# A change to a kernel

A Trainium2 kernel in raw Bass. Each change is traced through the code before it is run; then its result is given, and at the end why.

## The inputs

From the reference program:

~~~python
D_MODEL = 1024
BATCH = 1
SEQ = 256
DEPTH = 2
N_A_LAYERS = DEPTH // 2
N_B_LAYERS = DEPTH - N_A_LAYERS
LRU_WIDTH = 1280
LRU_BLOCK = 256
LRU_HEADS = LRU_WIDTH // LRU_BLOCK
CONV_WIDTH = 4
LRU_C = 8.0
N_HEADS = 8
N_KV_HEADS = 4
HEAD_DIM = 128
KV_GROUP = N_HEADS // N_KV_HEADS
MOBA_BLOCK = 256
MOBA_TOPK = 3
Q_CHUNK = 16
REL_BUCKETS = 32
REL_MAX_DIST = 128
D_FF = -(-8 * D_MODEL // (3 * 256)) * 256
RMS_EPS = 1e-6
NEG_INF = -1e30
DEPTH_2 = 1
GRID_W = 64
NORM_EPS = 1e-6
RWKV_HEADS = 8
RWKV_HEAD = 64
RWKV_W = RWKV_HEADS * RWKV_HEAD
DECAY_LORA = 64
ICLR_LORA = 64
GATE_LORA = 128
VRES_LORA = 32
RWKV_LN_EPS = 64e-5
N_DIR = 2
RWKV_COLS = 3 * RWKV_W + N_DIR * DECAY_LORA + N_DIR * ICLR_LORA + GATE_LORA
POOL_WINDOWS = (2, 4, 8, 16)
POOL_GROUPS = len(POOL_WINDOWS)
POOL_GROUP_W = 128
POOL_W = POOL_GROUPS * POOL_GROUP_W
ATT_HEADS = 8
ATT_KV_HEADS = 2
ATT_GROUP = ATT_HEADS // ATT_KV_HEADS
ATT_HEAD = 64
ATT_W = ATT_HEADS * ATT_HEAD
ROPE_THETA = 10000.0
def setup_inputs(seed=0):
    out = dict(first_inputs(seed))
    for name, value in second_inputs(seed + 1).items():
        if name != "x":
            out[name + "_2"] = value
    return out
def setup_inputs(seed=0):
    import zlib
    import numpy as np
    out = dict(_drawn_inputs(seed))
    spreads = {}
    factors = {'norm_mix': 5.992,
     'norm_ffn': 4.035,
     'lru_b_gates': 8.0,
     'kv_mod_b': 5.261,
     'kv_norm': 8.0,
     'rel_bias': 3.622,
     'rwkv_w2_2': 4.364,
     'rwkv_k_k_2': 3.687,
     'rwkv_ln_w_2': 3.194,
     'rwkv_ln_b_2': 7.976,
     'q_norm_2': 8.0,
     'k_norm_2': 8.0,
     'norm_ffn_2': 2.979}
    for name, (base, spread) in spreads.items():
        noise = np.random.default_rng([zlib.crc32(name.encode()), seed]).standard_normal(out[name].shape)
        drawn = base * np.exp(spread * noise) if base else spread * noise
        out[name] = __import__('jax').numpy.asarray(drawn.astype(out[name].dtype))
    for name, factor in factors.items():
        out[name] = (out[name] * factor).astype(out[name].dtype)
    return out
~~~

## The kernel

This version passes the check below. Parts that the changes do not touch are left out, as marked.

~~~python
import contextlib
import itertools
import math
import numpy as np
import concourse.bass as bass
from concourse import mybir
F32 = mybir.dt.float32
ALU = mybir.AluOpType
ACT = mybir.ActivationFunctionType
AX = mybir.AxisListType.X
P = 128
T = 256
# ... lines 13 to 23 left out
RW = 512
KR = RW // P
RWKV_COLS, POOL_W, ATT_COLS = 1920, 512, 768
WINDOWS = (2, 4, 8, 16)
EXPERTS, CAP = 16, 32
EPS = 1e-6
LN_EPS = 64e-5
# ... lines 31 to 37 stand in the diff
AT_NORM, AT_SCORES, AT_KEYS = 20, 4, 4
N_EARLY = 6
QW = D // 4
NORM_MIX0, NORM_FFN0, NORM_KV, NORM_FFN1, NORM_FINAL, NORM_MIX2, NORM_FFN2, NORM_OUT = range(8)
def columns():
    early = [
        ("c", KD), ("mod_b", 112), ("norm_mix0", KD), ("norm_mix1", KD), ("norm_ffn0", KD), ("norm_ffn1", KD),
        ("kv_norm", KD), ("final_norm", KD), ("conv_w", 4 * KL), ("conv_b", KL), ("b_gates", 2 * KL),
        ("lambda", KL), ("eps", 1), ("ln_eps", 1), ("zero", 1), ("one", 1), ("ident", P), ("ones", P),
    ]
    late = [
        ("norm_mix_2", KD), ("shift_prev", 15), ("shift_next", 15), ("w0", 2 * KR),
        ("a0", 2 * KR), ("k_k", KR), ("k_a", KR), ("r_k", KR), ("ln_w", KR), ("ln_b", KR), ("pool_scale", KR),
        ("q_norm", 1), ("k_norm", 1), ("norm_ffn_2", KD), ("norm_final", KD), ("rel_bias", HEADS),
# ... lines 52 to 58 stand in the diff
        out[name] = (at, n)
        at += n
    return out, at, sum(n for _, n in early)
COLS, NCOLS, EARLY_COLS = columns()
NTILES = (112 * KD + 20 * KD + LRU_HEADS * 8 + KD * KL + 2 * (2 * KF * KD + KD * KF) + 2 * KV_HEADS * KD + HEADS * KD
          + KD * HEADS + 25 * KD + 24 * KD + 24 * KR + KD * KD + EXPERTS * 3 * KD * KD)
# ... lines 65 to 69 left out
def tiles(ap, n):
    return ap.rearrange("p (a b) -> p a b", b=n)
def steps(gen, n):
    for _ in range(n):
        next(gen)
class Arena:
    def __init__(self, t, n, at=0):
        self.t, self.n, self.at = t, n, at
    def take(self, n):
        a = self.t[:, self.at:self.at + n]
        self.at += n
        assert self.at <= self.n, (self.at, self.n)
        return a
class Links:
    def __init__(self, e, sem):
        self.e, self.sem, self.n = e, sem, 0
    def __call__(self, ins):
        ins.then_inc(self.sem, 1)
        self.n += 1
    def wait(self):
        self.e.wait_ge(self.sem, self.n)
class Filler:
    def __init__(self, gen, left):
        self.gen, self.left = gen, left
    def __call__(self, n):
        for _ in range(min(n, self.left)):
            next(self.gen)
# ... lines 97 to 103 stand in the diff
ROUTE_PE = {"sum": 0, "aff": 2, "place": 3}
ROUTE_V = {"max": 0, "aff": 2, "affT": 3, "place": 4, "placeT": 5, "select": 6}
class Signals:
    def __init__(self, nc, ctx):
        def sem(name):
            return ctx.enter_context(nc.semaphore(name))
        self.consts, self.late, self.x_in, self.bias_out, self.stored, self.freed = [sem(n) for n in (
            "consts", "late", "x_in", "bias_out", "stored", "freed")]
        self.bias_in = [sem(f"bias_in{j}") for j in range(NT)]
        self.filled = [sem(f"filled{j}") for j in range(SLOTS)]
        self.ahead = [sem(f"ahead{j}") for j in range(AHEAD)]
        self.v_link, self.a_link, self.g_link, self.zeroed = [sem(n) for n in ("v_link", "a_link", "g_link", "zeroed")]
        self.col, self.col_out = sem("col"), sem("col_out")
        (self.x_flip, self.xT, self.square, self.square_v, self.sumsq, self.root, self.normed, self.h, self.res, self.tanh_c, self.silu,
         self.mod_sum, self.mod_row, self.mod_flip, self.mod) = [sem(n) for n in (
            "x_flip", "xT", "square", "square_v", "sumsq", "root", "normed", "h", "res", "tanh_c", "silu",
            "mod_sum", "mod_row", "mod_flip", "mod")]
        (self.ln_lambda, self.decay_consts, self.conv, self.gelu_in, self.gelu_tanh, self.gelu,
         self.gate_r, self.gate_exp, self.gate_i, self.gate_sig, self.gated_x, self.decay, self.decay_sq, self.one_less,
         self.mult, self.lru_z) = [sem(n) for n in (
            "ln_lambda", "decay_consts", "conv", "gelu_in", "gelu_tanh", "gelu",
            "gate_r", "gate_exp", "gate_i", "gate_sig", "gated_x", "decay", "decay_sq", "one_less", "mult", "lru_z")]
        self.ffn_gate, self.ffn_up, self.ffn_tanh, self.ffn_hid = [sem(n) for n in ("ffn_gate", "ffn_up", "ffn_tanh", "ffn_hid")]
        (self.rel, self.rel_row, self.v_out, self.score, self.biased, self.row_max, self.prob, self.scaled, self.p_flip, self.pT,
         self.o_sum, self.o_out) = [sem(n) for n in (
            "rel", "rel_row", "v_out", "score", "biased", "row_max", "prob", "scaled", "p_flip", "pT", "o_sum", "o_out")]
        (self.shifted, self.wg_tanh, self.lora_in, self.fill_sum, self.fill_out, self.branch_sum, self.branch_out) = [sem(n) for n in (
            "shifted", "wg_tanh", "lora_in", "fill_sum", "fill_out", "branch_sum", "branch_out")]
        (self.kk_sq, self.v_flip, self.v_tok, self.kk_sum, self.kk_max, self.kk_root, self.lora, self.lora_tanh, self.w_sig,
# ... lines 133 to 140 stand in the diff
            "mean_sum", "y_sq", "var_sum", "bonus_in", "bonus_sum", "bonus", "ln_root", "g_sum", "rwkv_out")]
        (self.qk_pe, self.qk_v, self.qk_a, self.pooled, self.pool_sum, self.yb, self.merged) = [sem(n) for n in (
            "qk_pe", "qk_v", "qk_a", "pooled", "pool_sum", "yb", "merged")]
        (self.h_flip, self.h_tok, self.route_pe, self.route_v, self.route_exp, self.x_sum, self.x_even, self.x_odd) = [sem(n) for n in (
            "h_flip", "h_tok", "route_pe", "route_v", "route_exp", "x_sum", "x_even", "x_odd")]
        (self.g4, self.e_gate, self.g_flip, self.comb, self.e_tanh, self.e_up, self.e_act, self.e_hid, self.e_flip, self.e_hidT, self.e_down,
         self.e_y, self.e_mix) = [sem(n) for n in (
            "g4", "e_gate", "g_flip", "comb", "e_tanh", "e_up", "e_act", "e_hid", "e_flip", "e_hidT", "e_down", "e_y", "e_mix")]
        self.out_flip, self.out_even, self.out_odd = [sem(n) for n in ("out_flip", "out_even", "out_odd")]
class Unit:
    def __init__(self, arena):
        self.QR = [arena.take(2 * NT * P) for _ in range(2)]
        self.BT = [arena.take(T) for _ in range(2)]
        self.CT = [arena.take(T) for _ in range(2)]
        self.BCtok = arena.take(4 * P)
# ... lines 156 to 162 stand in the diff
        def sbuf(name, n):
            return ctx.enter_context(nc.sbuf_tensor(name, [P, n], F32))
        self.ring = sbuf("weight_ring", SLOTS * TPC * P)
# ... lines 166 to 173 left out
        self.rstd = sbuf("rstd", T)
        n = (nc.sbuf_bytes_remaining // 4 - 64) if not callable(nc.sbuf_bytes_remaining) else nc.sbuf_bytes_remaining() // 4 - 64
        self.n = n
# ... lines 177 to 183 stand in the diff
        self.xpad = tiles(a.take(KL * (T + 3)), T + 3)
        self.xc, self.rg, self.ig, self.aa = [a.take(KL * T) for _ in range(4)]
        self.gs = [a.take(T) for _ in range(2)]
        self.cvec = a.take(4 * KL)
        a = Arena(area, n)
        self.hid = tiles(a.take(KF * T), T)
# ... lines 190 to 202 left out
        a.at = KR * T
        self.raw = a.take(15 * T)
        TW = T + 2
        self.stage = [area[:, n - (2 - j) * TW:n - (1 - j) * TW] for j in range(2)]
        self.mid = a.take(15)
        raw = self.raw
        self.rT, self.kT_, self.vT = raw[:, 0:KR * T], raw[:, KR * T:2 * KR * T], raw[:, 2 * KR * T:3 * KR * T]
# ... lines 210 to 216 stand in the diff
        self.f2 = [a.take(NT * (P + 1)) for _ in range(2)]
        self.ym, self.y2, self.bo = [a.take(T) for _ in range(3)]
        self.att_ = a.take(6 * T)
        self.att = tiles(self.att_, T)
        self.PW = PW = 16 + T
        self.zb = tiles(a.take(4 * PW), PW)
# ... lines 223 to 247 left out
        self.affT, self.wk, self.mk, self.ps_ = [a.take(T)[0:EXPERTS, :] for _ in range(4)]
# ... lines 249 to 256 left out
    def col(self, name, j=0, n=1):
        a = COLS[name][0] + j
        return self.pk[:, a:a + n]
# ... lines 260 to 265 left out
    def tile(self, name, k, col, n=1):
# ... lines 267 to 285 left out
def tensor_program(e, m, s, feed):
    B, hT, ident = m.B, m.hT, m.ident
    blocks_done = itertools.count()
    def mm(out, lhsT, rhs, start, stop):
        return e.matmul(out, lhsT, rhs, start=start, stop=stop, skip_group_check=True)
    def fed(out, lhsT, rhs, start, stop):
        feed.pass_on(mm(out, lhsT, rhs, start, stop))
    def flip(out, in_):
        n = in_.shape[0]
        return e.transpose(out, in_, ident[0:n, 0:n])
    def mod_blocks(*blocks):
        ends = []
        def rows_to_columns():
# ... lines 299 to 304 left out
            flip(B[7][:, 3 * P:4 * P], m.mod_rows[:, 3 * P:4 * P]).then_inc(s.mod_flip, 1)
# ... lines 306 to 380 left out
    for hh in range(LRU_HEADS):
# ... lines 382 to 405 left out
    def ffn(layer, norm_in, h_at, norm_out, fill):
        for f in range(KF):
            for half, (name, sem) in enumerate((("gate", s.ffn_gate), ("up", s.ffn_up))):
# ... lines 409 to 414 left out
                for k in range(KD):
# ... lines 416 to 420 left out
                    else:
                        mm(out, w, hT[:, k, :], False, True).then_inc(sem, 1)
# ... lines 423 to 542 left out
    def background2():
        for br, src in enumerate((m.yaT, m.ybT)):
            for n in range(KD):
# ... lines 546 to 550 left out
                for k in range(KR):
                    if n == 0:
                        if br == 0:
                            e.wait_ge(s.rwkv_out, KR)
# ... lines 555 to 562 left out
    fill = Filler(itertools.chain(background(), background2()), (10 + N_EARLY) * KD)
    def tile_of(c, d):
        return c if d == 0 else 1 - c
    def prepare(ct, un):
# ... lines 567 to 576 left out
        mm(B[6][:, 0:T], m.blk, m.sq, True, True).then_inc(s.kk_sum, 1)
        yield
        for d in range(2):
            lo = 64 * d
# ... lines 581 to 586 left out
            mm(B[6][:, T:2 * T], m.col("a2", ct * P, P)[lo:lo + 64, :], m.ad[lo:lo + 64, :], True, True).then_inc(s.lora, 1)
# ... lines 588 to 594 left out
        for j, src in enumerate((un.BT, un.CT)):
            for d in range(2):
                c = tile_of(0, d)
                out = flip(B[6][:, (2 * j + d) * P:(2 * j + d + 1) * P], src[d][:, c * P:(c + 1) * P])
        out.then_inc(s.bc_flip, 1)
    def gram(bank, un, left, c, hh, sem):
        for d in range(2):
            t = tile_of(c, d)
# ... lines 603 to 608 stand in the diff
                if c:
                    e.wait_ge(s.masked_c, 4 * ct + hh + 1)
                elif ct:
                    e.wait_ge(s.rwkv_out, ct)
# ... lines 613 to 615 left out
        for c in range(2):
# ... lines 617 to 622 left out
            for d in range(2):
                t = tile_of(c, d)
                out = B[4][:, d * P:(d + 1) * P]
                if c:
                    mm(out, un.QR[d][:, 2 * t * P:(2 * t + 1) * P], m.sbd[d], True, False)
                for hh in range(2):
                    ins = mm(out[:, 64 * hh:64 * hh + 64], m.LCb[c][:, (2 * d + hh) * P:(2 * d + hh + 1) * P],
                             un.vs[:, t * P + 64 * hh:t * P + 64 * hh + 64], not c, True)
# ... lines 631 to 641 stand in the diff
            if c == 0:
                e.wait_ge(s.bc_tok, ct + 1)
                for d in range(2):
                    t = tile_of(c, d)
                    out = B[4 + d][:, 0:P]
                    mm(out, un.Btok[:, d * P:(d + 1) * P], m.Ub[:, d * P:(d + 1) * P], True, False)
                    mm(out, un.Ctok[:, d * P:(d + 1) * P], un.vs[:, t * P:(t + 1) * P], False, True).then_inc(s.s_sum, 1)
# ... lines 649 to 663 left out
        mm(B[4][:, 0:T], m.blk, m.yaT[:, ct * T:(ct + 1) * T], True, True).then_inc(s.mean_sum, 1)
        yield
        e.wait_ge(s.y_sq, ct + 1)
        mm(B[4][:, 0:T], m.blk, m.y2, True, True).then_inc(s.var_sum, 1)
        e.wait_ge(s.bonus_in, ct + 1)
        mm(B[5][:, 0:T], m.blk, m.bo, True, True).then_inc(s.bonus_sum, 1)
# ... lines 670 to 674 left out
    def invert(ct, un, others):
        slot, ended = itertools.count(1), object()
        def between():
            if next(slot) % EVERY == 0:
                fill(1)
            while others and next(others[0], ended) is ended:
# ... lines 681 to 720 stand in the diff
    for _ in prepare(0, m.units[0]):
        fill(FIRST)
    tail = iter(())
    for ct in range(KR):
        ahead = prepare(ct + 1, m.units[(ct + 1) % 2]) if ct + 1 < KR else iter(())
        invert(ct, m.units[ct % 2], [tail, ahead])
        tail = finish(ct, m.units[ct % 2])
    for _ in tail:
        fill(LAST)
# ... lines 730 to 737 stand in the diff
        ins = mm(B[n // 2][:, n % 2 * T:(n % 2 + 1) * T], m.blk, m.asq[:, n * T:(n + 1) * T], True, True)
        if n % 2 or n == 4:
            ins.then_inc(s.qk_pe, 1)
# ... lines 741 to 749 left out
    e.wait_ge(s.bc_tok, KR)
    for j in range(NT):
        ins = flip(B[6][:, j * P:(j + 1) * P], m.att[:, 5, j * P:(j + 1) * P])
    ins.then_inc(s.qk_pe, 1)
    def scores2(i):
# ... lines 755 to 757 left out
        else:
            e.wait_ge(s.qk_v, QK_V["keys"])
# ... lines 760 to 767 left out
    def values2(i):
        hd, j = items[i]
        g, lo = hd // 4, 64 * (hd % 2)
# ... lines 771 to 823 left out
    e.wait_ge(s.yb, KR)
# ... lines 825 to 830 left out
        ins = flip(B[4][0:EXPERTS, j * P:(j + 1) * P], m.aff[:, j * EXPERTS:(j + 1) * EXPERTS])
# ... lines 832 to 834 left out
        ins = flip(B[4][:, j * EXPERTS:(j + 1) * EXPERTS], m.ps_[:, j * P:(j + 1) * P])
# ... lines 836 to 851 left out
    e.wait_ge(s.zeroed, ZEROED["experts"])
# ... lines 853 to 897 left out
def scalar_program(e, m, s, dram):
    B, hT, xT = m.B, m.hT, m.xT
    link = Links(e, s.a_link)
    blocks_done = itertools.count()
    def act(out, in_, f, **kw):
        return e.activation(out, in_, f, **kw)
    def mod_blocks(*blocks):
        ends = []
        def rows_to_columns():
# ... lines 907 to 910 left out
            act(m.mod_rows[:, :], (B[4] if i % 2 else B[6])[:, :], ACT.Copy).then_inc(s.mod_row, 1)
# ... lines 912 to 923 left out
    def root(norm):
        e.wait_ge(s.sumsq, norm + 1)
        act(m.rstd[:, :], B[5][:, 0:T], ACT.Sqrt, scale=1.0 / D, bias=m.col("eps")).then_inc(s.root, 1)
    def shift(dst, at, vec):
        for k in range(KD):
            e.wait_ge(s.normed, at + k + 1)
# ... lines 930 to 937 left out
    act(m.silu_c[:, :], m.col("c", 0, KD), ACT.Tanh, scale=0.5).then_inc(s.tanh_c, 1)
# ... lines 939 to 948 left out
    for n in range(2 * KL):
        steps(early, share(n, 2 * KL, 2))
        e.wait_ge(s.col, COL["lru_in"] + n + 1)
        if n < KL:
            act(m.xpad[:, n, 3:3 + T], B[n % 4][:, 0:T], ACT.Copy).then_inc(s.col_out, 1)
        else:
            j = n - KL
            act(m.y_br[:, j * T:(j + 1) * T], B[n % 4][:, 0:T], ACT.Copy).then_inc(s.col_out, 1)
            e.wait_ge(s.gelu_in, j + 1)
            act(m.gs[j % 2], m.gs[j % 2], ACT.Tanh, scale=math.sqrt(2.0 / math.pi)).then_inc(s.gelu_tanh, 1)
    e.dma_start(m.pk[:, EARLY_COLS:NCOLS], dram["packed"][:, EARLY_COLS:NCOLS]).then_inc(s.late, 16)
    later = mod_blocks(3, 4, 6, 5)
    for hh in range(LRU_HEADS):
        steps(later, 1)
        for n in range(2):
# ... lines 964 to 966 left out
            act(rg, rg, ACT.Exp, scale=-1.0).then_inc(s.gate_exp, 1)
        for n in range(2):
# ... lines 969 to 972 left out
            act(m.ig[:, c * T:(c + 1) * T], B[2 + n][:, 0:T], ACT.Tanh, scale=0.5, bias=m.cvec[:, 2 * KL + c:2 * KL + c + 1]).then_inc(s.gate_i, 1)
        e.wait_ge(s.gate_sig, hh + 1)
        for c in (2 * hh, 2 * hh + 1):
# ... lines 976 to 978 left out
            act(m.rg[:, o], m.rg[:, o], ACT.Tanh, scale=m.cvec[:, KL + c:KL + c + 1]).then_inc(s.decay, 1)
    e.wait_ge(s.one_less, LRU_HEADS)
    act(m.rg, m.rg, ACT.Sqrt, scale=0.25).then_inc(s.mult, 1)
    steps(later, 2 * KD - LRU_HEADS)
    squares(NORM_FFN0)
    def ffn(layer, norm_in, at, norm_out, fill):
        root(norm_in)
        shift(hT, at, m.mods(layer, 3))
        for f in range(KF):
# ... lines 988 to 990 left out
            act(m.sig[f % 2], B[2 * (f % 2)][:, 0:T], ACT.Tanh, scale=0.5).then_inc(s.ffn_tanh, 1)
# ... lines 992 to 995 left out
    act(m.brow, B[4][0:HEADS, :], ACT.Copy).then_inc(s.rel_row, 1)
# ... lines 997 to 1005 left out
    for n in range(KV_HEADS):
        e.wait_ge(s.col, COL["k"] + n + 1)
        act(m.KT[:, n, :], B[n][:, 0:T], ACT.Copy).then_inc(s.col_out, 1)
    e.wait_ge(s.col, COL["v"] + 1)
    act(m.VV[:, 0, :], B[4][:, :], ACT.Copy).then_inc(s.col_out, 1)
    for n in range(HEADS):
        e.wait_ge(s.col, COL["q"] + n + 1)
        act(m.QT[:, n, :], B[n % 4][:, 0:T], ACT.Copy).then_inc(s.col_out, 1)
    items = [(hd, j) for hd in range(HEADS) for j in range(NT)]
    n_items = len(items)
    for i in range(n_items + 3):
# ... lines 1017 to 1021 left out
        if 0 <= i - 2 < n_items:
# ... lines 1023 to 1026 left out
            act(m.ptb[(i - 2) % NBUF][:, 0:(j + 1) * P], B[2 + i % 2][:, 0:(j + 1) * P], ACT.Copy).then_inc(s.pT, 1)
# ... lines 1028 to 1036 left out
    for n in range(15):
        e.wait_ge(s.col, COL["in2"] + n + 1)
        if n < 2:
            e.wait_ge(s.zeroed, ZEROED["stage"])
        else:
            e.wait_ge(s.shifted, n - 1)
        act(m.stage[n % 2][:, 1:T + 1], B[n % 4][:, 0:T], ACT.Copy).then_inc(s.col_out, 1)
    e.wait_ge(s.shifted, 15)
    act(m.wd, m.wd, ACT.Tanh).then_inc(s.wg_tanh, 1)
    act(m.gd, m.gd, ACT.Tanh, scale=0.5).then_inc(s.wg_tanh, 1)
    def background():
        for i in range(34):
# ... lines 1049 to 1052 left out
            if i < 6:
                act(m.att[:, i, :], ps, ACT.Copy).then_inc(s.fill_out, 1)
            elif i < 10:
                if i == 6:
                    e.wait_ge(s.zeroed, ZEROED["pool_in"])
                act(m.zb[:, i - 6, 8:8 + T], ps, ACT.Copy).then_inc(s.fill_out, 1)
            else:
                act(m.gates[i - 10], ps, ACT.Tanh, scale=0.5).then_inc(s.fill_out, 1)
            yield
    fill = Filler(itertools.chain(background(), itertools.repeat(None)), (10 + N_EARLY) * KD)
    def prepare(ct, un):
# ... lines 1064 to 1068 left out
        act(un.vs, B[6][:, 0:T], ACT.Copy).then_inc(s.v_tok, 1)
# ... lines 1070 to 1073 left out
        for d in range(2):
# ... lines 1075 to 1079 left out
            act(m.a_, B[6][:, T:2 * T], ACT.Tanh, scale=0.5, bias=m.half0[:, (2 + d) * KR + ct:(2 + d) * KR + ct + 1]).then_inc(s.lora_tanh, 1)
            yield
            e.wait_ge(s.w_sig, 2 * ct + d + 1)
            act(m.w_, m.w_, ACT.Exp, scale=-math.exp(-0.5)).then_inc(s.w_exp, 1)
# ... lines 1084 to 1088 left out
        act(un.BCtok, B[6][:, :], ACT.Copy).then_inc(s.bc_tok, 1)
    def finish(ct, un):
        for _ in range(10):
            yield
        e.wait_ge(s.var_sum, ct + 1)
        act(m.rstd[:, :], B[4][:, 0:T], ACT.Sqrt, scale=1.0 / 64, bias=m.col("ln_eps")).then_inc(s.ln_root, 1)
        yield
        yield
    def invert(ct, un, others):
        slot, ended = itertools.count(1), object()
        def between():
            if next(slot) % EVERY == 0:
# ... lines 1101 to 1120 stand in the diff
    for _ in prepare(0, m.units[0]):
        fill(FIRST)
    tail = iter(())
    for ct in range(KR):
        ahead = prepare(ct + 1, m.units[(ct + 1) % 2]) if ct + 1 < KR else iter(())
        invert(ct, m.units[ct % 2], [tail, ahead])
        tail = finish(ct, m.units[ct % 2])
    for _ in tail:
        fill(LAST)
    fill(fill.left)
    fill.left = (24 - N_EARLY) * KD + 2 * KD * KR
# ... lines 1132 to 1135 left out
    act(y, y, ACT.Exp, scale=-0.5).then_inc(s.qk_a, 1)
# ... lines 1137 to 1140 left out
    act(m.vtok, B[6][:, 0:T], ACT.Copy).then_inc(s.qk_a, 1)
    for i in range(n_items + 3):
        if i < n_items:
# ... lines 1144 to 1146 left out
            if i % 2 == 0 and i < 2 * KR:
                g = i // 2
                e.wait_ge(s.pool_sum, g + 1)
                act(m.ybT[:, g * T:(g + 1) * T], B[6][:, 0:T], ACT.Copy, scale=m.col("pool_scale", g)).then_inc(s.yb, 1)
            fill(AT_SCORES)
        if 0 <= i - 2 < n_items:
# ... lines 1153 to 1155 left out
            act(m.ptb2[(i - 2) % NBUF], B[2 + i % 2][:, 0:T], ACT.Copy).then_inc(s.pT, 1)
# ... lines 1157 to 1164 left out
    for j in range(NT):
        for q in range(2):
            e.wait_ge(s.h_flip, 2 * j + q + 1)
            act(m.htok[:, j, q * 512:(q + 1) * 512], B[2 * j + q][:, :], ACT.Copy).then_inc(s.h_tok, 1)
# ... lines 1169 to 1172 left out
    for k in range(1, KD, 2):
        e.wait_ge(s.x_sum, k + 1)
        act(m.xall[:, k * 512:(k + 1) * 512], B[k % 4][:, :], ACT.Copy).then_inc(s.x_odd, 1)
    for x in range(EXPERTS):
# ... lines 1177 to 1179 left out
        act(m.comb, B[2][:, 0:T], ACT.Copy).then_inc(s.comb, 1)
# ... lines 1181 to 1183 left out
        act(m.act_, B[0][:, 0:QW], ACT.Tanh, scale=0.5).then_inc(s.e_tanh, 1)
# ... lines 1185 to 1190 left out
    for j in range(NT):
        e.wait_ge(s.out_flip, 2 * j + 1)
        act(res[:, j, 0:512], B[2 * j][:, :], ACT.Copy).then_inc(s.out_even, 1)
def vector_program(e, m, s):
    B, hT, xT = m.B, m.hT, m.xT
# ... lines 1196 to 1198 left out
    col = m.col
    def tt(out, a, b, op):
        return e.tensor_tensor(out, a, b, op)
    def ts(out, a, s1, s2, op0, op1=None):
        return e.tensor_scalar(out, a, s1, s2, op0, op1) if s2 is not None else e.tensor_scalar(out, a, s1, None, op0)
# ... lines 1204 to 1232 left out
    def normalise(dst, g, sem):
        for k in range(KD):
            stt(dst[:, k, :], xT[:, k, :], g[:, k:k + 1], m.rstd[:, :], ALU.mult, ALU.mult).then_inc(sem, 1)
# ... lines 1236 to 1245 left out
    e.tensor_copy(tiles(m.silu32[:, :], 32), m.silu_c[:, :].unsqueeze(2).to_broadcast([P, KD, 32])).then_inc(s.silu, 1)
# ... lines 1247 to 1250 left out
    ts(m.cvec[:, 0:KL], m.cvec[:, 0:KL], -8.0, None, ALU.mult).then_inc(s.decay_consts, 1)
# ... lines 1252 to 1260 left out
    e.wait_ge(s.zeroed, ZEROED["pad"])
# ... lines 1262 to 1278 left out
    for hh in range(LRU_HEADS):
        o = slice(2 * hh * T, (2 * hh + 2) * T)
        steps(later, 1)
        for n in range(2):
            c = 2 * hh + n
            e.wait_ge(s.col, COL["gate"] + 4 * hh + n + 1)
            ts(m.rg[:, c * T:(c + 1) * T], B[n][:, 0:T], col("b_gates", c), -80.0, ALU.add, ALU.max).then_inc(s.gate_r, 1)
# ... lines 1286 to 1328 left out
    for i in range(n_items + 3):
# ... lines 1330 to 1341 left out
        if 0 <= i - 2 < n_items:
# ... lines 1343 to 1347 left out
            ts(pb, pb, st[:, 2:3], None, ALU.mult).then_inc(s.scaled, 1)
# ... lines 1349 to 1379 left out
    ts(m.gd, m.gd, 0.5, 0.5, ALU.mult, ALU.add).then_inc(s.lora_in, 1)
# ... lines 1381 to 1396 left out
                    tt(m.mg[:, n, :], m.mg[:, n, :], m.part[n % 2], ALU.add).then_inc(s.branch_out, 1)
                yield
    fill = Filler(background2(), (10 + N_EARLY) * KD)
# ... lines 1400 to 1406 stand in the diff
        return ap.rearrange("p (d h n) -> p d h n", d=2, h=2)
    def prepare(ct, un):
        sl = slice(ct * T, (ct + 1) * T)
# ... lines 1410 to 1418 left out
        ts(sq, B[6][:, 0:T], 1e-24, None, ALU.max).then_inc(s.kk_max, 1)
# ... lines 1420 to 1424 left out
        for d in range(2):
# ... lines 1426 to 1428 left out
            ts(w_, w_, 0.5, 0.5, ALU.mult, ALU.add).then_inc(s.w_sig, 1)
# ... lines 1430 to 1472 left out
    def finish(ct, un):
        sl = slice(ct * T, (ct + 1) * T)
        for c in range(2):
            for hh in range(2):
                both = B[4 + hh][:, :].rearrange("p (d c n) -> p d c n", d=2, c=2)
                e.wait_ge(s.gram_c, 4 * ct + 2 * c + hh + 1)
                tt(v4(m.LCb[c])[:, :, hh, :], both[:, :, 0, :], strict, ALU.mult)
                tt(v4(m.MCb[c])[:, :, hh, :], both[:, :, 1, :], incl, ALU.mult).then_inc(s.masked_c, 1)
            yield
        for c in range(2):
            e.wait_ge(s.r_sum, 2 * ct + c + 1)
            e.tensor_copy(m.Rb, B[4][:, 0:2 * P]).then_inc(s.r_out, 1)
            yield
            e.wait_ge(s.u_sum, 2 * ct + c + 1)
            ts(m.Ub, B[5][:, 0:2 * P], -1.0, None, ALU.mult).then_inc(s.u_out, 1)
            yield
            if c == 0:
                for d in range(2):
                    e.wait_ge(s.s_sum, 2 * ct + d + 1)
                    stt(m.sbd[d], B[4 + d][:, 0:P], un.psc[d], m.blk, ALU.mult, ALU.mult).then_inc(s.state, 1)
# ... lines 1493 to 1504 left out
        stt(bo, un.ksum, col("r_k", ct), m.rT[:, sl], ALU.mult, ALU.mult).then_inc(s.bonus_in, 1)
# ... lines 1506 to 1525 left out
    def invert(ct, un, others):
        slot, ended = itertools.count(1), object()
        def between():
            if next(slot) % EVERY == 0:
                fill(1)
# ... lines 1531 to 1556 stand in the diff
        fill(FIRST)
    tail = iter(())
    for ct in range(KR):
        ahead = prepare(ct + 1, m.units[(ct + 1) % 2]) if ct + 1 < KR else iter(())
        invert(ct, m.units[ct % 2], [tail, ahead])
        tail = finish(ct, m.units[ct % 2])
    for _ in tail:
        fill(LAST)
    fill(fill.left)
    fill.left = (24 - N_EARLY) * KD + 2 * KD * KR
# ... lines 1567 to 1572 left out
    for j in range(3):
        c0, c1 = 2 * j * T, min(2 * j + 2, 5) * T
        e.wait_ge(s.qk_pe, QK_PE["sum"] + j + 1)
        ts(z[:, c0:c1], B[j][:, 0:c1 - c0], 1.0 / 64, EPS, ALU.mult, ALU.add).then_inc(s.qk_v, 1)
# ... lines 1577 to 1597 left out
    e.wait_ge(s.zeroed, ZEROED["keys"])
# ... lines 1599 to 1605 left out
    for i in range(n_items + 3):
# ... lines 1607 to 1614 left out
        if 0 <= i - 2 < n_items:
# ... lines 1616 to 1619 left out
            ts(pb, pb, st[:, 2:3], None, ALU.mult).then_inc(s.scaled, 1)
            fill(AT_KEYS)
        if 0 <= i - 3 < n_items:
            hd, j = items[i - 3]
            lo, at = 64 * (hd % 2), hd // 2 * T + j * P
            e.wait_ge(s.o_sum, n_items + i - 2)
            e.tensor_copy(m.ycT[lo:lo + 64, at:at + P], B[4 + (i - 3) % 2][lo:lo + 64, 0:P]).then_inc(s.o_out, 1)
# ... lines 1627 to 1636 left out
    for j in range(NT):
# ... lines 1638 to 1641 left out
        ts(st[:, 1:2], st[:, 0:1], -1.0, None, ALU.mult).then_inc(s.route_v, 1)
# ... lines 1643 to 1647 left out
        ins = ts(af, af, st[:, 3:4], None, ALU.mult)
# ... lines 1649 to 1655 left out
    for _ in range(CAP // 8):
# ... lines 1657 to 1667 left out
    ts(m.ps_, m.ps_, -1.0, None, ALU.add).then_inc(s.route_v, 1)
# ... lines 1669 to 1679 left out
        ins = tt(gselv[:, j], selv[:, j], av, ALU.mult)
# ... lines 1681 to 1720 left out
def pool_program(e, m, s):
    link = Links(e, s.g_link)
    col = m.col
    def tt(out, a, b, op):
        return e.tensor_tensor(out, a, b, op)
    e.wait_ge(s.xT, KD)
    e.memset(m.xpad[:, :, 0:3], 0.0).then_inc(s.zeroed, 1)
# ... lines 1728 to 1737 left out
    for hh in range(LRU_HEADS):
# ... lines 1739 to 1742 left out
    e.wait_ge(s.res, 4 * KD)
    for j in range(2):
        e.memset(m.stage[j], 0.0).then_inc(s.zeroed, 1)
# ... lines 1746 to 1766 stand in the diff
            e.memset(m.kz[g][hh], 0.0).then_inc(s.zeroed, 1)
    e.memset(m.s1, 0.0).then_inc(s.zeroed, 1)
    e.memset(m.s2, 0.0).then_inc(s.zeroed, 1)
    e.wait_ge(s.zeroed, ZEROED["pool"])
    PW = m.PW
    for g, w in enumerate(WINDOWS):
# ... lines 1773 to 1780 left out
        lo = w // 2
        link(tt(m.pooled[:, g, :], cur[:, 8 - lo:8 - lo + T], col("inv_cnt", g * T, T), ALU.mult))
        link.wait()
        tt(m.pooled[:, g, :], m.pooled[:, g, :], m.zb[:, g, 8:8 + T], ALU.subtract).then_inc(s.pooled, 1)
    e.wait_ge(s.x_even, 4)
    e.wait_ge(s.x_odd, 4)
    e.memset(m.zeros, 0.0).then_inc(s.zeroed, 1)
# ... lines 1788 to 1801 left out
def build(nc, dram):
    with contextlib.ExitStack() as ctx:
# ... lines 1804 to 1807 left out
        def _(e):
            sync_program(e, m, s, dram)
        @block.tensor
        def _(e):
# ... lines 1812 to 1815 left out
        def _(e):
            vector_program(e, m, s)
        @block.scalar
        def _(e):
            scalar_program(e, m, s, dram)
        @block.gpsimd
        def _(e):
# ... lines 1823 to 1831 left out
def constants():
    c = {}
    p = np.arange(P)
    eye = np.eye(P, dtype=np.float32)
    c["ident"], c["ones"] = eye, np.ones((P, P), np.float32)
    c["blk"] = (p[:, None] // 64 == p[None, :] // 64).astype(np.float32)
    c["pair"] = eye[p ^ 1]
    c["half"] = eye[p ^ 64]
    c["eps"], c["ln_eps"] = np.full((P, 1), EPS, np.float32), np.full((P, 1), LN_EPS, np.float32)
# ... lines 1841 to 1849 stand in the diff
    j = (p % 64) // 2
    c["cos"] = np.cos(ang)[:, j].T.astype(np.float32)
    c["sin"] = (np.sin(ang)[:, j].T * np.where(p % 2 == 0, -1.0, 1.0)[:, None]).astype(np.float32)
    rows = []
    for w in WINDOWS:
        lo, hi = w // 2, w - w // 2 - 1
# ... lines 1856 to 1866 left out
    def put(name, a, at=0):
        s = COLS[name][0] + at
        pk[:a.shape[0], s:s + a.shape[1]] = a
    def vec(name, v, at=0):
# ... lines 1871 to 1930 left out
~~~

## The check

Each version is built for the chip and then run in the instruction-level simulator with its race detector on. The run must end, and the outputs must be finite and agree with the reference within bounds. A version can fail by a data race, a semaphore race, a deadlock, NaN or inf, wrong values, a read of memory that it has not written, or a refusal by the build. The simulator fills memory that was never written with NaN and refuses most reads of bytes that still belong to an earlier tile. The race detector takes semaphore waits and drains, with what follows from them, as order. Queue order serves between TensorE's matmuls and transposes, except in the row-tile case below; on another engine it does not order a compute instruction's write after an earlier compute instruction's read, whatever the distance. It also counts as data races, when nothing orders them, two engines on one PSUM bank and 32-partition quadrant, reads included; two matmuls from different row tiles of one tiling mode into one bank and quadrant; and two Pool instructions in which different Q7 cores both read or both write the same 16 partitions, the cores being counted from each operand's start partition. A wait on an engine's compute instruction covers its earlier compute instructions. Most reads of SBUF or PSUM bytes last written under another tensor's name are refused, padding included.

## Change 1, to the kernel above

~~~diff
--- before.py
+++ after.py
@@ -31,7 +31,8 @@
 SLOTS = 6
 TPC = 16
 AHEAD = 8
-LEVELS = 7
+LEVELS = 6
+HALF = P // 2
 NBUF = 4
 FIRST, LAST = 3, 2
 START, EVERY = 6, 3
@@ -52,7 +53,7 @@
         ("w2", RW), ("a2", RW), ("g2", RW), ("pool_w", 4 * P), ("router", KD * EXPERTS),
         ("iota", CAP), ("blk", P), ("pair", P), ("half", P),
         ("cos", T), ("sin", T), ("inv_cnt", 4 * T), ("onehot", 2 * T),
-        ("strict", 2 * P), ("incl", 2 * P), ("level", LEVELS * P),
+        ("strict", 2 * P), ("incl", 2 * P), ("level", LEVELS * HALF), ("eye", HALF),
     ]
     at, out = 0, {}
     for name, n in early + late:
@@ -97,7 +98,7 @@
             self.left -= 1
 COL = {"lru_in": 0, "gate": 20, "k": 40, "v": 44, "q": 46, "in2": 54, "merge": 69}
 COL_OUT = {"lru_in": 0, "k": 20, "v": 24, "q": 25, "in2": 33}
-ZEROED = {"pad": 1, "stage": 3, "pool_in": 4, "scan": 6, "keys": 10, "pool": 12, "experts": 13}
+ZEROED = {"pad": 1, "stage": 3, "pool_in": 4, "scan": 6, "inverse": 8, "keys": 12, "pool": 14, "experts": 15}
 QK_V = {"sq": 0, "var": 5, "normed": 9, "rotated": 9, "roped": 15, "keys": 16}
 QK_PE = {"sum": 0, "rot": 3, "half": 8, "v": 9}
 QK_A = {"rsqrt": 1, "v": 2}
@@ -133,8 +134,8 @@
          self.w_exp, self.prepared, self.bc_flip, self.bc_tok) = [sem(n) for n in (
             "kk_sq", "v_flip", "v_tok", "kk_sum", "kk_max", "kk_root", "lora", "lora_tanh", "w_sig",
             "w_exp", "prepared", "bc_flip", "bc_tok")]
-        (self.gram_b, self.masked_b, self.level_b, self.xt, self.bx_sum, self.bx, self.xbx_sum, self.xt_flip, self.xt_back) = [sem(n) for n in (
-            "gram_b", "masked_b", "level_b", "xt", "bx_sum", "bx", "xbx_sum", "xt_flip", "xt_back")]
+        (self.gram_b, self.masked_b, self.corner, self.level_b, self.xt, self.xf, self.bx_sum, self.bx, self.xbx_sum, self.xt_flip, self.xt_back) = [sem(n) for n in (
+            "gram_b", "masked_b", "corner", "level_b", "xt", "xf", "bx_sum", "bx", "xbx_sum", "xt_flip", "xt_back")]
         (self.gram_c, self.masked_c, self.r_sum, self.r_out, self.u_sum, self.u_out, self.s_sum, self.state, self.y_sum, self.y_out,
          self.mean_sum, self.y_sq, self.var_sum, self.bonus_in, self.bonus_sum, self.bonus, self.ln_root, self.g_sum, self.rwkv_out) = [sem(n) for n in (
             "gram_c", "masked_c", "r_sum", "r_out", "u_sum", "u_out", "s_sum", "state", "y_sum", "y_out",
@@ -156,7 +157,7 @@
         self.Btok, self.Ctok = self.BCtok[:, 0:2 * P], self.BCtok[:, 2 * P:4 * P]
         self.psc = [arena.take(1) for _ in range(2)]
         self.ksum, self.vs = arena.take(T), arena.take(T)
-        self.XT = [arena.take(4 * P) for _ in range(2)]
+        self.XF = arena.take(8 * P)
         self.MB = [arena.take(4 * P) for _ in range(2)]
 class Memory:
     def __init__(self, nc, ctx):
@@ -177,7 +178,7 @@
         self.area = area = sbuf("arena", n)
         self.B = [ctx.enter_context(nc.psum_tensor(f"bank{b}", [P, 512], F32)) for b in range(8)]
         self.xT, self.hT = tiles(self.xT_[:, :], T), tiles(self.hT_[:, :], T)
-        self.ident, self.ones, self.blk = self.col("ident", 0, P), self.col("ones", 0, P), self.col("blk", 0, P)
+        self.ident, self.ones, self.blk, self.eye = self.col("ident", 0, P), self.col("ones", 0, P), self.col("blk", 0, P), self.col("eye", 0, HALF)
         self.xin = tiles(Arena(area, n).take(NT * D), D)
         a = Arena(area, n)
         self.y_br = a.take(KL * T)
@@ -210,7 +211,10 @@
         self.wd, self.ad, self.gd = [raw[:, (12 + j) * T:(13 + j) * T] for j in range(3)]
         self.half0, self.omk = a.take(4 * KR), a.take(KR)
         self.units = [Unit(a), Unit(a)]
-        self.LTb, self.Bm, self.Xb, self.Tb, self.LCb, self.MCb = [[a.take(4 * P) for _ in range(2)] for _ in range(6)]
+        self.LCb, self.MCb = [[a.take(4 * P) for _ in range(2)] for _ in range(2)]
+        self.LT, self.LO, self.T6 = a.take(8 * HALF), a.take(4 * HALF), a.take(4 * HALF)
+        self.XX = [a.take(8 * HALF) for _ in range(2)]
+        self.Bm, self.Tb = [a.take(8 * HALF) for _ in range(2)], [a.take(4 * HALF) for _ in range(2)]
         self.Rb, self.Ub = a.take(2 * P), a.take(2 * P)
         self.sbd = [a.take(P) for _ in range(2)]
         self.kk, self.sq, self.w_, self.a_, self.u_, self.inv_ = [a.take(T) for _ in range(6)]
@@ -603,6 +607,10 @@
             out = mm(bank[:, 2 * d * P:2 * (d + 1) * P], left[d][64 * hh:64 * hh + 64, t * P:(t + 1) * P],
                      un.QR[d][64 * hh:64 * hh + 64, 2 * t * P:2 * (t + 1) * P], True, True)
         out.then_inc(sem, 1)
+    def halves(bank, at, left, lat, right, rat, start=True, stop=True):
+        for lo in (0, HALF):
+            ins = mm(bank[lo:lo + HALF, at:at + HALF], left[lo:lo + HALF, lat:lat + HALF], right[lo:lo + HALF, rat:rat + HALF], start, stop)
+        return ins
     def finish(ct, un):
         for c in range(2):
             for hh in range(2):
@@ -631,11 +639,12 @@
             ins.then_inc(s.r_sum, 1)
             yield
             e.wait_ge(s.r_out, 2 * ct + c + 1)
-            e.wait_ge(s.xt, 14 * ct + 14)
+            e.wait_ge(s.xf, ct + 1)
             for d in range(2):
                 for hh in range(2):
                     col = slice(d * P + 64 * hh, d * P + 64 * hh + 64)
-                    ins = mm(B[5][:, col], un.XT[c][:, (2 * d + hh) * P:(2 * d + hh + 1) * P], m.Rb[:, col], True, True)
+                    q = 4 * c + 2 * d + hh
+                    ins = mm(B[5][:, col], un.XF[:, q * P:(q + 1) * P], m.Rb[:, col], True, True)
             ins.then_inc(s.u_sum, 1)
             yield
             e.wait_ge(s.u_out, 2 * ct + c + 1)
@@ -681,40 +690,67 @@
                 others.pop(0)
         e.wait_ge(s.prepared, 2 * ct + 2)
         if ct:
-            e.wait_ge(s.xt, 14 * ct)
-            e.wait_ge(s.bx, 12 * ct)
+            e.wait_ge(s.xt, 12 * ct)
+            e.wait_ge(s.xf, ct)
         else:
             e.wait_ge(s.col_out, COL_OUT["in2"] + 15)
         for c in range(2):
+            for d in range(2):
+                t = tile_of(c, d)
+                for hh in range(2):
+                    rows = slice(HALF * hh, HALF * (hh + 1))
+                    ins = mm(B[2 * c + hh][:, 2 * d * P:2 * (d + 1) * P], un.BT[d][rows, t * P:(t + 1) * P],
+                             un.QR[d][rows, 2 * t * P:2 * (t + 1) * P], True, True)
+                    if d:
+                        ins.then_inc(s.gram_b, 1)
+        fill(START)
+        e.wait_ge(s.corner, 4 * ct + 4)
+        for c in range(2):
+            e.wait_ge(s.xt, 12 * ct + c + 1)
+            for q in range(4):
+                ins = halves(B[2 * c], q * HALF, m.XX[c], q * HALF, m.eye, 0)
+            ins.then_inc(s.xt_flip, 1)
+            between()
+        for lv in range(1, LEVELS):
+            bm = m.Bm[lv % 2]
+            e.wait_ge(s.level_b, LEVELS * ct + lv + 1)
+            for c in range(2):
+                if lv == 1:
+                    e.wait_ge(s.xt_back, 2 * ct + c + 1)
+                else:
+                    e.wait_ge(s.xt, 12 * ct + 2 * (lv - 1) + c + 1)
+                for q in range(4):
+                    ins = halves(B[2 * c], q * HALF, bm, (4 * c + q) * HALF, m.XX[c], (4 + q) * HALF)
+                ins.then_inc(s.bx_sum, 1)
+                between()
+            for c in range(2):
+                e.wait_ge(s.bx, 11 * ct + 2 * (lv - 1) + c + 1)
+                for q in range(4):
+                    halves(B[2 * c + 1], q * HALF, m.Tb[c], q * HALF, m.XX[c], q * HALF)
+                for q in range(4):
+                    ins = halves(B[2 * c + 1], (4 + q) * HALF, m.XX[c], q * HALF, m.Tb[c], q * HALF)
+                ins.then_inc(s.xbx_sum, 1)
+                between()
+        e.wait_ge(s.xt, 12 * ct + 12)
+        for c in range(2):
             for hh in range(2):
-                gram(B[2 * c + hh], un, un.BT, c, hh, s.gram_b)
-        fill(START)
-        for lv in range(LEVELS):
-            if lv:
-                for c in range(2):
-                    e.wait_ge(s.level_b, 14 * ct + 2 * lv + c + 1)
-                    e.wait_ge(s.xt_back, 12 * ct + 2 * (lv - 1) + c + 1)
-                    for q in range(4):
-                        col = slice(q * P, (q + 1) * P)
-                        ins = mm(B[2 * c][:, col], m.Bm[c][:, col], m.Xb[c][:, col], True, True)
-                    ins.then_inc(s.bx_sum, 1)
-                    between()
-                for c in range(2):
-                    e.wait_ge(s.bx, 12 * ct + 2 * (lv - 1) + c + 1)
-                    e.wait_ge(s.xt, 14 * ct + 2 * (lv - 1) + c + 1)
-                    for q in range(4):
-                        col = slice(q * P, (q + 1) * P)
-                        ins = mm(B[2 * c + 1][:, col], m.Tb[c][:, col], un.XT[c][:, col], True, True)
-                    ins.then_inc(s.xbx_sum, 1)
-                    between()
-            if lv < LEVELS - 1:
-                for c in range(2):
-                    e.wait_ge(s.xt, 14 * ct + 2 * lv + c + 1)
-                    for q in range(4):
-                        col = slice(q * P, (q + 1) * P)
-                        ins = flip(B[2 * c][:, col], un.XT[c][:, col])
-                    ins.then_inc(s.xt_flip, 1)
-                between()
+                at = (2 * c + hh) * HALF
+                for d in range(2):
+                    lo, to = HALF * d, HALF * (1 - d)
+                    q = (4 + 2 * d + hh) * HALF
+                    ins = mm(B[0][to:to + HALF, at:at + HALF], m.LO[lo:lo + HALF, at:at + HALF], m.XX[c][lo:lo + HALF, q:q + HALF], True, True)
+        ins.then_inc(s.bx_sum, 1)
+        between()
+        e.wait_ge(s.bx, 11 * ct + 11)
+        for c in range(2):
+            for hh in range(2):
+                at = (2 * c + hh) * HALF
+                for d in range(2):
+                    lo, to = HALF * d, HALF * (1 - d)
+                    q = (2 * d + hh) * HALF
+                    ins = mm(B[1][lo:lo + HALF, at:at + HALF], m.T6[to:to + HALF, at:at + HALF], m.XX[c][to:to + HALF, q:q + HALF], True, True)
+        ins.then_inc(s.xbx_sum, 1)
+        between()
         while others:
             between()
     e.wait_ge(s.lora_in, 1)
@@ -730,8 +766,7 @@
     fill(fill.left)
     fill.left = (24 - N_EARLY) * KD + 2 * KD * KR
     e.wait_ge(s.col_out, COL_OUT["in2"] + 15)
-    e.wait_ge(s.xt, 14 * KR)
-    e.wait_ge(s.bx, 12 * KR)
+    e.wait_ge(s.xf, KR)
     e.wait_ge(s.rwkv_out, KR)
     for n in range(5):
         e.wait_ge(s.qk_v, QK_V["sq"] + n + 1)
@@ -1101,20 +1136,42 @@
                 fill(1)
             while others and next(others[0], ended) is ended:
                 others.pop(0)
+        for c in range(2):
+            for hh in range(2):
+                e.wait_ge(s.masked_b, 4 * ct + 2 * c + hh + 1)
+                for d in range(2):
+                    lo, at = HALF * d, (2 * c + hh) * HALF
+                    from_ = 2 * d * P + HALF * (1 - d)
+                    ins = act(m.LO[lo:lo + HALF, at:at + HALF], B[2 * c + hh][lo:lo + HALF, from_:from_ + HALF], ACT.Copy)
+                ins.then_inc(s.corner, 1)
         fill(START)
-        for lv in range(LEVELS):
-            if lv:
-                for c in range(2):
-                    e.wait_ge(s.bx_sum, 12 * ct + 2 * (lv - 1) + c + 1)
-                    act(m.Tb[c], B[2 * c][:, :], ACT.Copy).then_inc(s.bx, 1)
-                    between()
-                for c in range(2):
-                    between()
-            if lv < LEVELS - 1:
-                for c in range(2):
-                    e.wait_ge(s.xt_flip, 12 * ct + 2 * lv + c + 1)
-                    act(m.Xb[c], B[2 * c][:, :], ACT.Copy).then_inc(s.xt_back, 1)
+        for c in range(2):
+            e.wait_ge(s.xt_flip, 2 * ct + c + 1)
+            act(m.XX[c][:, 4 * HALF:8 * HALF], B[2 * c][:, 0:4 * HALF], ACT.Copy).then_inc(s.xt_back, 1)
+            between()
+        for lv in range(1, LEVELS):
+            for c in range(2):
+                e.wait_ge(s.bx_sum, 11 * ct + 2 * (lv - 1) + c + 1)
+                act(m.Tb[c], B[2 * c][:, 0:4 * HALF], ACT.Copy).then_inc(s.bx, 1)
                 between()
+            for c in range(2):
+                between()
+        e.wait_ge(s.bx_sum, 11 * ct + 11)
+        act(m.T6, B[0][:, 0:4 * HALF], ACT.Copy).then_inc(s.bx, 1)
+        between()
+        xf = un.XF.rearrange("p (c q n) -> p c q n", c=2, q=4)
+        if ct == 0:
+            e.wait_ge(s.zeroed, ZEROED["inverse"])
+        for c in range(2):
+            for lo in (0, HALF):
+                act(xf[lo:lo + HALF, c, :, lo:lo + HALF], tiles(m.XX[c][lo:lo + HALF, 0:4 * HALF], HALF), ACT.Copy)
+        e.wait_ge(s.xbx_sum, 11 * ct + 11)
+        for d in range(2):
+            lo, to = HALF * d, HALF * (1 - d)
+            ins = act(xf[lo:lo + HALF, :, 2 * d:2 * d + 2, to:to + HALF], B[1][lo:lo + HALF, 0:4 * HALF].rearrange("p (c h n) -> p c h n", c=2, h=2),
+                      ACT.Copy, scale=-1.0)
+        ins.then_inc(s.xf, 1)
+        between()
         while others:
             between()
     e.wait_ge(s.lora_in, 1)
@@ -1400,7 +1457,7 @@
     e.wait_ge(s.zeroed, ZEROED["scan"])
     zero = col("zero").to_broadcast([P, P])
     strict, incl = tiles(col("strict", 0, 2 * P), P), tiles(col("incl", 0, 2 * P), P)
-    id4 = m.ident.unsqueeze(1).to_broadcast([P, 4, P])
+    eye4 = m.eye.unsqueeze(1).to_broadcast([P, 4, HALF])
     def tile_of(c, d):
         return c if d == 0 else 1 - c
     def v4(ap):
@@ -1531,26 +1588,30 @@
             while others and next(others[0], ended) is ended:
                 others.pop(0)
         for c in range(2):
+            lt = m.LT[:, 4 * c * HALF:4 * (c + 1) * HALF].rearrange("p (d h n) -> p d h n", d=2, h=2)
             for hh in range(2):
                 both = B[2 * c + hh][:, :].rearrange("p (d c n) -> p d c n", d=2, c=2)
                 e.wait_ge(s.gram_b, 4 * ct + 2 * c + hh + 1)
-                tt(v4(m.LTb[c])[:, :, hh, :], both[:, :, 0, :], strict, ALU.mult)
+                for lo in (0, HALF):
+                    rows = slice(lo, lo + HALF)
+                    tt(lt[rows, :, hh, :], both[rows, :, 0, lo:lo + HALF], strict[rows, :, lo:lo + HALF], ALU.mult)
                 tt(v4(un.MB[c])[:, :, hh, :], both[:, :, 1, :], incl, ALU.mult).then_inc(s.masked_b, 1)
         fill(START)
-        for lv in range(LEVELS):
-            if lv == 0:
-                for c in range(2):
-                    e.wait_ge(s.level_b, 14 * ct + c + 1)
-                    tt(tiles(un.XT[c], P), id4, tiles(m.Bm[c], P), ALU.subtract).then_inc(s.xt, 1)
-            else:
-                for c in range(2):
-                    between()
-                for c in range(2):
-                    e.wait_ge(s.xbx_sum, 12 * ct + 2 * (lv - 1) + c + 1)
-                    tt(un.XT[c], un.XT[c], B[2 * c + 1][:, :], ALU.subtract).then_inc(s.xt, 1)
-                    between()
-            if lv < LEVELS - 1:
+        e.wait_ge(s.level_b, LEVELS * ct + 1)
+        for c in range(2):
+            tt(tiles(m.XX[c][:, 0:4 * HALF], HALF), eye4, tiles(m.Bm[0][:, 4 * c * HALF:4 * (c + 1) * HALF], HALF), ALU.subtract).then_inc(s.xt, 1)
+            between()
+        for lv in range(1, LEVELS):
+            for c in range(2):
                 between()
+            for c in range(2):
+                if lv == 1:
+                    e.wait_ge(s.xt_back, 2 * ct + c + 1)
+                e.wait_ge(s.xbx_sum, 11 * ct + 2 * (lv - 1) + c + 1)
+                tt(m.XX[c], m.XX[c], B[2 * c + 1][:, :], ALU.subtract).then_inc(s.xt, 1)
+                between()
+        between()
+        between()
         while others:
             between()
     for _ in prepare(0, m.units[0]):
@@ -1746,21 +1807,20 @@
     e.memset(m.zb[:, :, :], 0.0).then_inc(s.zeroed, 1)
     for d in range(2):
         e.memset(m.f2[d], 1.0).then_inc(s.zeroed, 1)
+    for un in m.units:
+        e.memset(un.XF, 0.0).then_inc(s.zeroed, 1)
     e.wait_ge(s.late, 16)
-    level = tiles(col("level", 0, LEVELS * P), P)
+    level = tiles(col("level", 0, LEVELS * HALF), HALF)
     for ct in range(KR):
         for lv in range(LEVELS):
-            for c in range(2):
-                if lv == 0:
-                    e.wait_ge(s.masked_b, 4 * ct + 2 * c + 2)
-                    if ct:
-                        e.wait_ge(s.bx, 12 * ct)
-                elif lv == 1:
-                    e.wait_ge(s.xt, 14 * ct + c + 1)
-                else:
-                    e.wait_ge(s.bx, 12 * ct + 2 * (lv - 2) + c + 1)
-                mk = level[:, lv, :].unsqueeze(1).to_broadcast([P, 4, P])
-                tt(tiles(m.Bm[c], P), tiles(m.LTb[c], P), mk, ALU.mult).then_inc(s.level_b, 1)
+            if lv == 0:
+                e.wait_ge(s.masked_b, 4 * ct + 4)
+            elif lv == 2:
+                e.wait_ge(s.xt, 12 * ct + 2)
+            elif lv > 2:
+                e.wait_ge(s.bx, 11 * ct + 2 * (lv - 2))
+            mk = level[:, lv, :].unsqueeze(1).to_broadcast([P, 8, HALF])
+            tt(tiles(m.Bm[lv % 2], HALF), tiles(m.LT, HALF), mk, ALU.mult).then_inc(s.level_b, 1)
     e.wait_ge(s.rwkv_out, KR)
     for g in range(2):
         for hh in range(2):
@@ -1841,9 +1901,11 @@
     c["zero"], c["one"] = np.zeros((P, 1), np.float32), np.ones((P, 1), np.float32)
     c["iota"] = np.tile(np.arange(CAP, dtype=np.float32), (P, 1))
     s, t = p[:, None], p[None, :]
+    sh, th = (p % HALF)[:, None], p[None, :HALF]
     c["strict"] = np.concatenate([s < t, s > t], 1).astype(np.float32)
+    c["eye"] = (sh == th).astype(np.float32)
     c["incl"] = np.concatenate([s <= t, s >= t], 1).astype(np.float32)
-    c["level"] = np.concatenate([((s >> (l + 1)) == (t >> (l + 1))) & ((s >> l) != (t >> l)) for l in range(LEVELS)], 1).astype(np.float32)
+    c["level"] = np.concatenate([((sh >> (l + 1)) == (th >> (l + 1))) & ((sh >> l) != (th >> l)) for l in range(LEVELS)], 1).astype(np.float32)
     tok = np.arange(T)
     freqs = (10000.0 ** (-np.arange(0, 32, 2, dtype=np.float32) / 32)).astype(np.float32)
     ang = np.concatenate([(tok // 64)[:, None] * freqs, (tok % 64)[:, None] * freqs], 1).astype(np.float32)
~~~

### Trace

1. Hunks in order.
 - LEVELS 7→6, HALF=64.
 - Packed columns: "level" 896→384, new "eye" 64.
 - ZEROED gains "inverse" 8; keys/pool/experts become 12/14/15.
 - Semaphores `corner` and `xf` added.
 - Unit: XT (1024 columns) becomes XF (1024).
 - Memory: `m.eye`; LTb, Xb and the old Bm, Tb go; LT, LO, T6, XX, new Bm, Tb come.
 - Tensor: `halves`; `finish` reads XF; `invert` rewritten over B[0..3]; tail waits changed.
 - Scalar: corner copies into LO, one flip copy, Tb, T6, XF.
 - Vector: LT from diagonal blocks, XX updates.
 - Pool: XF memsets, Bm masking in eight blocks.
 - Constants: "eye", half-size "level".

2. Space. Old m buffers: 12×512=6144 columns. New: LCb/MCb 2048, LT 512, LO 256, T6 256, XX 1024, Bm 1024, Tb 512 = 5632. XF equals XT in size. The packed tensor shrinks by 448 columns. The arena needs 512 fewer and is offered more, so the assert in `take` is no nearer.

3. ZEROED. Pool increments: pad 1, stage 2-3, zb 4, f2 5-6, XF 7-8, four kz 9-12, s1/s2 13-14, zeros 15. All constants match. Semaphore names printed sum to about 156, below the 256 on the core that the Trainium skill's overview page gives, of which some are reserved.

4. Mathematics, diagonal blocks. LT index is 4c+2d+hh, from `lt` with (d h n); `Bm` is read at `(4 * c + q) * HALF` with q=2d+hh, matching. Level 0: `eye4` minus Bm[0] gives XT = I − masked Lᵀ. The flip computes XTᵀ·eye; `m.eye` stacks two 64-identities, so rows 64-127 also work. Level lv: Bmᵀ·X = LX = Tb. Then Tbᵀ·XT = (XLX)ᵀ into columns 0-255 and XTᵀ·Tb = XLX into 256-511. One subtract updates XX = [XT|X]. Masks l=0..5 cover a 64-block.

5. Is the off-diagonal block placed right in both directions? d=0: "strict" is s<t, so the corner is rows 0-63, columns 64-127; `from_` = 0+64, lo=0. d=1: rows 64-127, columns 256+0. Both lie wholly inside the strict region, so no mask is owed. First product: LOᵀ·X11 = L21·X11, at partitions `to`. Second: T6[to]ᵀ·XT[to] = (L21X11)ᵀX22ᵀ at partitions `lo`. The copy with scale −1.0 puts it at rows lo, columns `to`. This is the corner of the transposed inverse. The remaining corner must be zero; Pool's memset supplies it and no q is shared between directions, so it stays zero on reuse. `finish` reads q=4c+2d+hh, matching `xf`.

6. Counts per ct. xt: 2+5·2=12. bx_sum: 10+1=11; bx 11; xbx_sum 11; xt_flip 2; xt_back 2; level_b 6; corner 4; masked_b 4; xf 1. Waits at ct=0, lv=1: level_b 2, xt_back c+1, bx c+1. lv=3: xt 4+c+1, bx 4+c+1. lv=5: xt 8+c+1 (lv 4 gives 9, 10), bx 9, 10; then xt 12, bx 11. All are reached, and at ct=3 the bases 36, 33, 18 and 6 agree. gram_b: with d outer, increments come at d=1 for hh=0 then 1, so value 4ct+2c+hh+1 means bank 2c+hh is complete.

7. Row tiles. Could two row tiles meet in one bank and quadrant? Gram: row tile 64·hh goes to bank 2c+hh, so different banks. `halves`: row tile lo writes partitions lo, separate quadrants. First corner product: tile 0 writes B[0] 64-127 and tile 64 writes 0-63, the reverse of the earlier pairing. The earlier B[0] writes at lv=5 go to `bx_sum`, ACT, and the PE wait on bx; ordered. B[1] reversal: lv=5 sums reach `xt`, and PE waits xt 12. The next gram into B[0]/B[1] follows `e.wait_ge(s.xf, ct)`, where xf waited on xbx_sum 11. Gram to `halves` in B[0], B[2] is separated by `corner`; B[1], B[3] too. Closed.

8. Bank sharing between engines. DVE reads a gram bank, then increments masked_b on its last read; ACT reads that bank only after that masked_b. PE writes no gram bank again until corner 4ct+4. B[2c] after the flip is rewritten only after xt_back, later after bx. B[2c+1] at lv is rewritten after xt of lv−1, waited in the bx_sum loop. ACT reads B[0] for T6 while PE's next product goes to B[1], after bx 11. ACT reads B[1] after xbx_sum 11, and DVE's read ended at xt. Closed.

9. SBUF reuse.
 - Bm[0], lv 2: waits xt 12ct+2, the level-0 readers. Bm[1], lv 3: bx 11ct+2, level 1's products. lv 4 and 5: bx +4 and +6. lv 0 and 1 at a new ct: masked_b follows gram_b, which follows PE's wait on xf, after all products.
 - LT: DVE rewrites after gram_b; Pool's last read led to level_b 6, which PE waited on.
 - Tb[c]: bx_sum of lv follows xt of lv−1, after the product that read Tb.
 - XX: ACT writes the X half once and DVE waits xt_back at lv 1. XT is rewritten at ct+1 behind gram_b, hence behind xf, so ACT's diagonal copies are done. ACT's diagonal copies see the final XT: bx_sum 11 follows PE's wait on xt 12.
 - DVE reading its own earlier XX passes through PE's wait on xt and xbx_sum.
 - XF: unit reuse two ct later; ACT's write follows bx_sum of ct+2, which follows on PE the `finish(ct)` products drained by `while others`.

10. First writes. LO, T6, Tb, LT, XX are fully written before being read (both row halves and all column blocks). `m.eye` is in the late columns like `blk`; its packing loop is left out. XF zeros: ACT waits zeroed 8 once, and PE gets the order through xf. The memset comes after `s.res` 4·KD; which earlier arrays lay under these columns is in omitted lines, but the f2 and zb memsets have the same gate in the same arena. That leaves a small uncertainty.

11. Lockstep. `between` calls: PE 2+20+2=24; ACT 2+20+1+1=24; DVE 2+20+2=24. Could ACT's new corner wait before `fill(START)` stall PE? PE issues all grams before its fill, DVE masks before its fill, and ACT needs only masked_b. Segment by segment, main work needs only the same or earlier segments: T6 in 23 follows product one in 23; XF in 24 follows product two in 24. No cycle.

12. Legality. `halves` has K=64, M=64, N=64 at partitions 0 or 64, operands starting alike; the cross products use row 0 with column 64 and the reverse, positions the TensorE page allows. Vector ops on row halves have one PSUM and one SBUF input from the same start. Pool touches SBUF only, always from partition 0, so Q7 cores stay on their own partitions. Tail: `xf` KR replaces xt and bx; PE already waited xt 48, so B[0..3] are free.

13. No fault stands. The riskiest access is the corner product into B[0] from the opposite row tile; `e.wait_ge(s.xt, 12 * ct + 12)` and the earlier bx waits close it. Remaining doubt lies in omitted lines: the arena under XF and other users of the renamed counters. The forecast is a pass.

Verdict before the run: it passes the check (chance of passing: 85 in 100).

### Result

The version passed the check. It also gave the right result on a Trainium2 chip.

## Why change 1 passed

A near version failed with a data race:

~~~text
PsumBankConflict: PSUM bank conflict (core 0): Activation READ(bank0) and the earlier DVE READ(bank0) both use PSUM bank 0, partitions 0-31, and nothing orders them: the earlier instruction is DVE instruction #497 and engine Activation is only synchronized with DVE instructions through #494.
Prior Instruction I-9009 : DVE TensorTensor out=[dt.float32@arena_set+9253:[[29392, 128], [256, 2], [1, 128]]] in=[dt.float32@bank0_set+128:[[512, 128], [256, 2], [1, 128]], dt.float32@packed_consts_set+5508:[[6212, 128], [1, 256]]] op=AluOpType.mult  update:S[masked_b]++1
[cut]
~~~

From that version to this one (the hunks that bear on the fault; 18 others are left out):

~~~diff
--- before.py
+++ after.py
@@ -1144,5 +1139,5 @@
         for c in range(2):
             for hh in range(2):
-                e.wait_ge(s.gram_b, 4 * ct + 2 * c + hh + 1)
+                e.wait_ge(s.masked_b, 4 * ct + 2 * c + hh + 1)
                 for d in range(2):
                     lo, at = HALF * d, (2 * c + hh) * HALF
~~~

The tightest place is the gram bank read by two engines. DVE masks each bank B[2c+hh] in three products; the last increments `masked_b`. ACT also copies that bank's off-diagonal 64×64 corners into LO. This version makes ACT wait with `e.wait_ge(s.masked_b, 4 * ct + 2 * c + hh + 1)`, so ACT reads only after DVE's last read of that bank.

The near version had `e.wait_ge(s.gram_b, ...)` there. That orders ACT only after the matmuls, and DVE waits on the same count, so both could read together. Its message names that pair: an Activation read of bank0 against DVE instruction #497, the product with `update:S[masked_b]++1`, on partitions 0-31, with ACT synchronized only through #494. The operands are reads on both sides; disjoint columns do not help.

The rule comes from the message and from the Trainium skill's PSUM page: two engines on one bank and 32-partition quadrant collide, reads included, and on the chip that page measured wrong data for ScalarE against VectorE reads. This version ran right on a chip; no chip run of the near version is shown.

PE's reuse of those banks is kept by `e.wait_ge(s.corner, 4 * ct + 4)`. The move from XT to XF is not what the message concerns.

The trace in hindsight. Step 8 decided it: "ACT reads that bank only after that masked_b" is the line that the near version lacked. Recounted: 6144 against 5632 arena columns, 156 printed semaphores, 24 `between` calls on each of the three engines, and xt 48 at the end all hold. Step 13 called the corner product into B[0] the riskiest access; the near version's run shows the gram-bank read to be the place that broke, and step 8 had already closed it. Step 10 rested on left-out lines for the arena under XF and for the packing of "eye"; the pass settles that doubt for this version.

To carry over. When a change gives a second engine a read of a PSUM bank and 32-partition quadrant that another engine already reads, check that something orders the two reads, such as a wait that covers that other reader's last access, and not only a wait on the matmul that filled the bank.
